# S5 branch: joint output projection for both halves of a channel block, with scratch tiles re-divided among tags

A Trainium2 kernel in Tile, reviewed for correctness before it was run.

## The reference

~~~python
import math
import jax, jax.numpy as jnp
from jax import lax
import numpy as np
D_MODEL = 2048
BATCH = 1
SEQ = 256
DEPTH = 1
CHUNK = 64
MIX_W = D_MODEL // 2
N_BRANCH = 3
LRU_W = MIX_W
LRU_BLOCKS = 16
LRU_BW = LRU_W // LRU_BLOCKS
CONV_W = 4
LRU_C = 8.0
ATT_HEADS = 8
ATT_HD = MIX_W // ATT_HEADS
ATT_LEFT_CHUNKS = 8
ATT_BAND = (ATT_LEFT_CHUNKS + 1) * CHUNK
MAX_REL = 128
N_REL = 2 * MAX_REL + 1
SSM_W = MIX_W
SSM_GROUP = 16
SSM_G = SSM_W // SSM_GROUP
SSM_P = 64
FFN_HIDDEN = -(-8 * D_MODEL // (3 * 256)) * 256
IN_SPLITS = [LRU_W, LRU_W, MIX_W, MIX_W, MIX_W, SSM_W]
IN_W = sum(IN_SPLITS) + N_BRANCH * D_MODEL
NORM_EPS = 1e-6
MASK_VALUE = -1e30
kernel_name = "hybrid_gated_lru_chunkattn_s5_encoder"
def rmsnorm(x, g):
    xf = x.astype(jnp.float32)
    xf = xf * lax.rsqrt(jnp.mean(xf * xf, axis=-1, keepdims=True) + NORM_EPS)
    return xf.astype(x.dtype) * g
def causal_dwconv(x, w, b):
    s = x.shape[1]
    xp = jnp.pad(x, ((0, 0), (CONV_W - 1, 0), (0, 0)))
    y = b
    for k in range(CONV_W):
        y = y + xp[:, k:k + s] * w[k]
    return y
def _lin_op(e1, e2):
    a1, b1 = e1
    a2, b2 = e2
    return a1 * a2, a2 * b1 + b2
def _complex_lin_op(e1, e2):
    ar1, ai1, br1, bi1 = e1
    ar2, ai2, br2, bi2 = e2
    return (ar2 * ar1 - ai2 * ai1,
            ar2 * ai1 + ai2 * ar1,
            ar2 * br1 - ai2 * bi1 + br2,
            ar2 * bi1 + ai2 * br1 + bi2)
def rg_lru_branch(xin, gate_in, conv_w, conv_b, wa, ba, wx, bx, lam):
    b_, s_, _ = xin.shape
    xc = causal_dwconv(xin, conv_w, conv_b).astype(jnp.float32)
    xb = xc.reshape(b_, s_, LRU_BLOCKS, LRU_BW)
    r = jax.nn.sigmoid(jnp.einsum("bsnk,nkj->bsnj", xb, wa.astype(jnp.float32)).reshape(b_, s_, LRU_W) + ba)
    i = jax.nn.sigmoid(jnp.einsum("bsnk,nkj->bsnj", xb, wx.astype(jnp.float32)).reshape(b_, s_, LRU_W) + bx)
    log_a = -LRU_C * r * jax.nn.softplus(-lam.astype(jnp.float32))
    a = jnp.exp(log_a)
    inp = jnp.sqrt(-jnp.expm1(2.0 * log_a)) * (i * xc)
    h = lax.associative_scan(_lin_op, (a, inp), axis=1)[1]
    return (h * jax.nn.gelu(gate_in.astype(jnp.float32))).astype(xin.dtype)
def chunk_attention_branch(q, k, v, rel_bias):
    b_, s_, _ = q.shape
    n_c = s_ // CHUNK
    qc = q.reshape(b_, n_c, CHUNK, ATT_HEADS, ATT_HD)
    pad = ((0, 0), (ATT_LEFT_CHUNKS, 0), (0, 0), (0, 0), (0, 0))
    kp = jnp.pad(k.reshape(b_, n_c, CHUNK, ATT_HEADS, ATT_HD), pad)
    vp = jnp.pad(v.reshape(b_, n_c, CHUNK, ATT_HEADS, ATT_HD), pad)
    band_idx = jnp.arange(n_c)[:, None] + jnp.arange(ATT_LEFT_CHUNKS + 1)[None, :]
    kb = kp[:, band_idx].reshape(b_, n_c, ATT_BAND, ATT_HEADS, ATT_HD)
    vb = vp[:, band_idx].reshape(b_, n_c, ATT_BAND, ATT_HEADS, ATT_HD)
    scores = jnp.einsum("bcqhd,bckhd->bchqk", qc, kb).astype(jnp.float32) * (ATT_HD ** -0.5)
    q_pos = ATT_LEFT_CHUNKS * CHUNK + jnp.arange(CHUNK)
    k_pos = jnp.arange(ATT_BAND)
    rel = jnp.clip(q_pos[:, None] - k_pos[None, :], -MAX_REL, MAX_REL) + MAX_REL
    bias = rel_bias.astype(jnp.float32)[:, rel]
    key_abs = (jnp.arange(n_c)[:, None] - ATT_LEFT_CHUNKS) * CHUNK + k_pos[None, :]
    valid = key_abs >= 0
    scores = jnp.where(valid[None, :, None, None, :], scores + bias[None, None], MASK_VALUE)
    p = jax.nn.softmax(scores, axis=-1).astype(v.dtype)
    o = jnp.einsum("bchqk,bckhd->bcqhd", p, vb)
    return o.reshape(b_, s_, MIX_W)
def s5_branch(u, a_re, a_im, b_re, b_im, c_re, c_im, d, log_step):
    b_, s_, _ = u.shape
    uf = u.astype(jnp.float32)
    ug = uf.reshape(b_, s_, SSM_G, SSM_GROUP)
    a_re = a_re.astype(jnp.float32)
    a_im = a_im.astype(jnp.float32)
    step = jnp.exp(log_step.astype(jnp.float32))[:, None]
    mag = jnp.exp(a_re * step)
    ang = a_im * step
    lb_re = mag * jnp.cos(ang)
    lb_im = mag * jnp.sin(ang)
    den = a_re * a_re + a_im * a_im
    nr = lb_re - 1.0
    coef_re = (nr * a_re + lb_im * a_im) / den
    coef_im = (lb_im * a_re - nr * a_im) / den
    b_re = b_re.astype(jnp.float32)
    b_im = b_im.astype(jnp.float32)
    bb_re = coef_re[..., None] * b_re - coef_im[..., None] * b_im
    bb_im = coef_re[..., None] * b_im + coef_im[..., None] * b_re
    bu_re = jnp.einsum("bsgh,gph->bsgp", ug, bb_re)
    bu_im = jnp.einsum("bsgh,gph->bsgp", ug, bb_im)
    ar = jnp.broadcast_to(lb_re, bu_re.shape)
    ai = jnp.broadcast_to(lb_im, bu_re.shape)
    _, _, xs_re, xs_im = lax.associative_scan(_complex_lin_op, (ar, ai, bu_re, bu_im), axis=1)
    y = (jnp.einsum("bsgp,ghp->bsgh", xs_re, c_re.astype(jnp.float32))
         - jnp.einsum("bsgp,ghp->bsgh", xs_im, c_im.astype(jnp.float32)))
    y = y.reshape(b_, s_, SSM_W) + d.astype(jnp.float32) * uf
    return y.astype(u.dtype)
def setup_inputs(seed: int = 0) -> dict:
    key = jax.random.key(seed)
    ks = jax.random.split(key, 32)
    f32 = jnp.float32
    def nrm(k, shape, scale):
        return jax.random.normal(k, shape, f32) * scale
    u_lam = jax.random.uniform(ks[8], (DEPTH, LRU_W), f32, 0.9, 0.999)
    p_lam = u_lam ** (1.0 / LRU_C)
    lru_lambda = jnp.log(p_lam) - jnp.log1p(-p_lam)
    n_idx = jnp.arange(SSM_P, dtype=f32)
    return {
        "x": nrm(ks[0], (BATCH, SEQ, D_MODEL), 1.0),
        "norm_mix_g": 1.0 + nrm(ks[1], (DEPTH, D_MODEL), 0.01),
        "w_in": nrm(ks[2], (DEPTH, D_MODEL, IN_W), D_MODEL ** -0.5),
        "gate_bias": nrm(ks[3], (DEPTH, N_BRANCH, D_MODEL), 0.01),
        "lru_conv_w": nrm(ks[4], (DEPTH, CONV_W, LRU_W), CONV_W ** -0.5),
        "lru_conv_b": nrm(ks[5], (DEPTH, LRU_W), 0.01),
        "lru_wa": nrm(ks[6], (DEPTH, LRU_BLOCKS, LRU_BW, LRU_BW), LRU_BW ** -0.5),
        "lru_ba": nrm(ks[7], (DEPTH, LRU_W), 0.01),
        "lru_wx": nrm(ks[9], (DEPTH, LRU_BLOCKS, LRU_BW, LRU_BW), LRU_BW ** -0.5),
        "lru_bx": nrm(ks[10], (DEPTH, LRU_W), 0.01),
        "lru_lambda": lru_lambda,
        "attn_rel_bias": nrm(ks[11], (DEPTH, ATT_HEADS, N_REL), 0.1),
        "ssm_a_re": -0.5 + nrm(ks[12], (DEPTH, SSM_G, SSM_P), 0.01),
        "ssm_a_im": math.pi * n_idx + nrm(ks[13], (DEPTH, SSM_G, SSM_P), 0.01),
        "ssm_b_re": nrm(ks[14], (DEPTH, SSM_G, SSM_P, SSM_GROUP), (2 * SSM_GROUP) ** -0.5),
        "ssm_b_im": nrm(ks[15], (DEPTH, SSM_G, SSM_P, SSM_GROUP), (2 * SSM_GROUP) ** -0.5),
        "ssm_c_re": nrm(ks[16], (DEPTH, SSM_G, SSM_GROUP, SSM_P), (2 * SSM_P) ** -0.5),
        "ssm_c_im": nrm(ks[17], (DEPTH, SSM_G, SSM_GROUP, SSM_P), (2 * SSM_P) ** -0.5),
        "ssm_d": nrm(ks[18], (DEPTH, SSM_W), 1.0),
        "ssm_log_step": jax.random.uniform(ks[19], (DEPTH, SSM_G), f32, math.log(1e-3), math.log(1e-1)),
        "ssm_w_glu": nrm(ks[20], (DEPTH, SSM_W, D_MODEL), SSM_W ** -0.5),
        "w_branch": nrm(ks[21], (DEPTH, N_BRANCH, MIX_W, D_MODEL), MIX_W ** -0.5),
        "w_out": nrm(ks[22], (DEPTH, D_MODEL, D_MODEL), D_MODEL ** -0.5),
        "norm_ffn_g": 1.0 + nrm(ks[23], (DEPTH, D_MODEL), 0.01),
        "w_ffn_gate": nrm(ks[24], (DEPTH, D_MODEL, FFN_HIDDEN), D_MODEL ** -0.5),
        "w_ffn_up": nrm(ks[25], (DEPTH, D_MODEL, FFN_HIDDEN), D_MODEL ** -0.5),
        "w_ffn_down": nrm(ks[26], (DEPTH, FFN_HIDDEN, D_MODEL), FFN_HIDDEN ** -0.5),
        "norm_final_g": 1.0 + nrm(ks[27], (D_MODEL,), 0.01),
    }
def reference(x, norm_mix_g, w_in, gate_bias, lru_conv_w, lru_conv_b, lru_wa, lru_ba, lru_wx, lru_bx,
              lru_lambda, attn_rel_bias, ssm_a_re, ssm_a_im, ssm_b_re, ssm_b_im, ssm_c_re, ssm_c_im,
              ssm_d, ssm_log_step, ssm_w_glu, w_branch, w_out, norm_ffn_g, w_ffn_gate, w_ffn_up,
              w_ffn_down, norm_final_g):
    b_, s_, _ = x.shape
    split_pts = [int(p) for p in np.cumsum(IN_SPLITS)]
    for l in range(DEPTH):
        h = rmsnorm(x, norm_mix_g[l])
        proj = h @ w_in[l]
        lru_x, lru_gate, q, k, v, ssm_u, gates = jnp.split(proj, split_pts, axis=-1)
        y_a = rg_lru_branch(lru_x, lru_gate, lru_conv_w[l], lru_conv_b[l], lru_wa[l], lru_ba[l],
                            lru_wx[l], lru_bx[l], lru_lambda[l])
        y_b = chunk_attention_branch(q, k, v, attn_rel_bias[l])
        y_c = jax.nn.gelu(s5_branch(ssm_u, ssm_a_re[l], ssm_a_im[l], ssm_b_re[l], ssm_b_im[l],
                                    ssm_c_re[l], ssm_c_im[l], ssm_d[l], ssm_log_step[l]))
        br_a = y_a @ w_branch[l, 0]
        br_b = y_b @ w_branch[l, 1]
        br_c = (y_c @ w_branch[l, 2]) * jax.nn.sigmoid(y_c @ ssm_w_glu[l])
        g = jax.nn.sigmoid(gates.reshape(b_, s_, N_BRANCH, D_MODEL) + gate_bias[l])
        merged = g[:, :, 0] * br_a + g[:, :, 1] * br_b + g[:, :, 2] * br_c
        x = x + merged @ w_out[l]
        h = rmsnorm(x, norm_ffn_g[l])
        x = x + (jax.nn.silu(h @ w_ffn_gate[l]) * (h @ w_ffn_up[l])) @ w_ffn_down[l]
    return rmsnorm(x, norm_final_g)
_drawn_inputs = setup_inputs
def setup_inputs(seed=0):
    import zlib
    import numpy as np
    out = dict(_drawn_inputs(seed))
    spreads = {}
    factors = {'norm_mix_g': 8.0,
     'gate_bias': 31.213,
     'lru_conv_b': 3.714,
     'lru_ba': 45.801,
     'lru_bx': 39.039,
     'attn_rel_bias': 7.154,
     'ssm_a_re': 64.0,
     'ssm_a_im': 38.312,
     'ssm_b_re': 54.408,
     'ssm_b_im': 53.864,
     'ssm_c_re': 54.36,
     'ssm_c_im': 53.856,
     'ssm_log_step': 39.808,
     'norm_ffn_g': 36.806,
     'norm_final_g': 31.872}
    for name, (base, spread) in spreads.items():
        noise = np.random.default_rng([zlib.crc32(name.encode()), seed]).standard_normal(out[name].shape)
        drawn = base * np.exp(spread * noise) if base else spread * noise
        out[name] = __import__('jax').numpy.asarray(drawn.astype(out[name].dtype))
    for name, factor in factors.items():
        out[name] = (out[name] * factor).astype(out[name].dtype)
    return out
~~~

## The kernel before

This version passed the check below.

Parts that the change does not touch are left out, as marked.

~~~python
import math
from contextlib import ExitStack
import numpy as np
import concourse.bass as bass
import concourse.tile as tile
from concourse import mybir
from concourse._compat import with_exitstack
F32 = mybir.dt.float32
F32R = mybir.dt.float32r
BF16 = mybir.dt.bfloat16
I32 = mybir.dt.int32
AF = mybir.ActivationFunctionType
ALU = mybir.AluOpType
AX = mybir.AxisListType
P = 128
S = 256
D = 2048
KT = D // P
MW = 1024
HID = 5632
NH = 8
EPS = 1e-6
MASK = -1e30
UK = 2
PRIO = 400
LOOK = 2
HOLD = 2
HBUF = 7
BUDGET = 1.45
WARM = 10
MAGIC = 12582912.0
# ... lines 32 to 34 left out
TWO_PI = 2.0 * math.pi
# ... lines 36 to 38 left out
SIN_S = 6.283185005187988
RB_EXT = 384
C_ID = 0
C_IOTA = 128
C_BM = 384
C_CM = 386
C_HPI = 390
C_TINY = 391
C_N = 392
R_G2, R_CW, R_CB, R_BA, R_BX, R_LAM, R_D = 0, 16, 48, 56, 64, 72, 80
R_N = 88
@with_exitstack
# ... lines 51 to 56 left out
):
    nc = tc.nc
    vec, act, pe = nc.vector, nc.scalar, nc.tensor
    x, out, w_in, w_glu, w_out = x[0], out[0], w_in[0], ssm_w_glu[0], w_out[0]
    w_gate, w_up, w_down = w_ffn_gate[0], w_ffn_up[0], w_ffn_down[0]
    const = ctx.enter_context(tc.tile_pool(name="const", bufs=1))
    wp = ctx.enter_context(tc.tile_pool(name="wp", bufs=3))
    big = ctx.enter_context(tc.tile_pool(name="big", bufs=1))
    tp = ctx.enter_context(tc.tile_pool(name="tp", bufs=2))
    pm = ctx.enter_context(tc.tile_pool(name="pm", bufs=4, space=bass.MemoryType.PSUM))
    ps = ctx.enter_context(tc.tile_pool(name="ps", bufs=4, space=bass.MemoryType.PSUM))
    def sm(name):
        return ps.tile([P, 512], F32, tag="sm", name=name)
    xa = big.tile([P, 2, D], F32, tag="A", name="xa")
    cst = const.tile([P, C_N], F32, name="cst")
    g1r = const.tile([KT, P], F32, name="g1r")
# ... lines 73 to 75 left out
    warm = tp.tile([P, 512], BF16, tag="t", name="warm")
    wsc = const.tile([P, 1], F32, name="wsc")
    nc.gpsimd.memset(warm, 0.0)
    nc.gpsimd.memset(wsc, 1.0)
    act.activation(wsc, wsc, AF.Sqrt)
    wps = sm("warm_ps")
    for _ in range(WARM):
        pe.matmul(wps, warm[:, :P], warm, start=True, stop=True)
    ident = cst[:, C_ID:C_ID + P]
    iota = cst[:, C_IOTA:C_IOTA + S]
    g1 = const.tile([P, KT], F32, name="g1")
    with tc.high_priority(offset=2 * PRIO):
        tps = sm("g1_ps")
        pe.transpose(tps[:, :KT], g1r, ident[:KT, :KT])
        vec.tensor_copy(g1, tps[:, :KT])
    prm = const.tile([P, R_N], F32, name="prm")
    def load_params():
        act.dma_start(cst[:, P:], consts[:, P:])
        prm_r = const.tile([P, P], F32, name="prm_r")
        act.dma_start(prm_r[R_G2:R_G2 + 16], norm_ffn_g[0].rearrange("(k p) -> k p", p=P))
        act.dma_start(prm_r[R_CW:R_CW + 32], lru_conv_w[0].rearrange("c (k p) -> (c k) p", p=P))
        for r0, src in ((R_CB, lru_conv_b), (R_BA, lru_ba), (R_BX, lru_bx), (R_LAM, lru_lambda), (R_D, ssm_d)):
            act.dma_start(prm_r[r0:r0 + 8], src[0].rearrange("(k p) -> k p", p=P))
        tps = sm("prm_ps")
        pe.transpose(tps[:, :R_N], prm_r[:R_N, :], ident[:R_N, :R_N])
        vec.tensor_copy(prm, tps[:, :R_N])
    def split(dst_hi, dst_lo, src, scale=None):
        if scale is None:
# ... lines 104 to 117 left out
    def expacc(dst, src, pool, tag):
        n = src.shape[-1]
        xc, kf, r = (pool.tile([P, n], F32, tag=f"{tag}{i}", name=f"{tag}{i}") for i in range(3))
        ki = pool.tile([P, n], I32, tag=f"{tag}3", name=f"{tag}3")
# ... lines 122 to 134 left out
    def add_job(src, kt, c0, body, pre=None):
        for k0 in range(0, kt, UK):
            steps.append((src, k0, c0, body, kt, pre if k0 == 0 else None))
    def load_unit(st, idx):
        src, k0, c0, _, _, _ = st
        raw = wp.tile([P, UK, 512], F32, tag="raw", name="raw", bufs=3)
# ... lines 141 to 144 left out
        for kk in range(UK):
# ... lines 146 to 149 left out
            else:
                hi = wp.tile([P, 512], F32R, tag="hi", name="hi", bufs=HBUF)
                lo = wp.tile([P, 512], F32R, tag="lo", name="lo", bufs=HBUF)
            split(hi, lo, raw[:, kk, :])
            parts.append((hi, lo))
        return parts
    def as_body(get_x, evac):
        acc = {}
        def body(k0, kt, parts):
            xh, xl = get_x()
            if k0 == 0:
                for h in range(2):
                    acc[h] = pm.tile([P, 512], F32, tag="mm", name="mm")
            for kk, (hi, lo) in enumerate(parts):
                k = k0 + kk
                for h in range(2):
                    hs = slice(h * P, (h + 1) * P)
                    pe.matmul(acc[h], xh[:, k, hs], hi, start=k == 0, stop=False)
                    pe.matmul(acc[h], xh[:, k, hs], lo, start=False, stop=False)
                    pe.matmul(acc[h], xl[:, k, hs], hi, start=False, stop=k == kt - 1)
            if k0 + UK == kt:
                evac(acc)
# ... lines 172 to 175 left out
    def run_steps(bg, budget):
        while state["done"] < len(steps):
            while state["loaded"] < min(len(steps), state["done"] + LOOK + 1):
                with tc.high_priority(offset=PRIO):
                    if state["loaded"] in on_load:
                        on_load[state["loaded"]]()
                    queue.append(load_unit(steps[state["loaded"]], state["loaded"]))
                state["loaded"] += 1
            src, k0, c0, body, kt, pre = steps[state["done"]]
            if pre is not None:
                pre()
            if state["done"] in on_step:
                on_step[state["done"]]()
            parts = queue.pop(0)
            late = deferred[:]
            deferred.clear()
# ... lines 192 to 196 left out
    xth = big.tile([P, KT, S], F32R, tag="TH", name="xth")
    xtl = big.tile([P, KT, S], F32R, tag="TL", name="xtl")
    def transpose_tokens(src, kt0, name):
        t = sm(name)
        for i in range(2):
            for h in range(2):
                pe.transpose(t[:, i * S + h * P:i * S + (h + 1) * P], src(h, kt0 + i), ident)
        return t
    def load_x(c):
# ... lines 206 to 216 left out
    mx = mix.enter_context(tc.tile_pool(name="mx", bufs=1))
    ss = const.tile([P, 2], F32, name="ss")
    scr = const.tile([P, 4], F32, name="scr")
    rstd = const.tile([P, 2], F32, name="rstd")
    ssx = const.tile([P, 2, 2], F32, name="ssx")
    def x_square(i):
        h, q = divmod(i, 2)
        junk = mx.tile([P, MW], F32, tag=f"y{i % 2}", name="junk")
# ... lines 225 to 228 left out
    u = mx.tile([P, NH, 2, P], F32, name="u")
    yt = {}
    O_LX, O_LG, O_Q, O_K, O_V, O_U, O_G = 0, 1024, 2048, 3072, 4096, 5120, 6144
# ... lines 232 to 234 left out
    def fm_evac(name, dst):
        def evac(acc):
            t = tp.tile([P, 2, 512], F32, tag="t", name="tm")
            for h in range(2):
                act.activation(t[:, h, :], acc[h], AF.Identity, scale=rstd[:, h:h + 1])
            def late():
# ... lines 241 to 243 left out
                ready.add(name)
            deferred.append(late)
        return evac
    for hf in range(2):
# ... lines 248 to 254 left out
    def lru_tiles(hf):
        def pre():
            xp = mx.tile([P, 4, S + 3], F32, tag="m4", name="xp", bufs=5)
# ... lines 258 to 260 left out
    def gate_tile(hf):
        def pre():
            lru[hf][1] = mx.tile([P, 4, S + 3], F32, tag="m4", name="gt", bufs=5)
# ... lines 264 to 269 left out
    def gate_jobs(br):
        def pre():
            if br == 0:
                merged[0] = big.tile([P, 2, D], F32, tag="B", name="merged")
                gb[br] = merged[0]
            else:
                gb[br] = big.tile([P, 2, D], F32, tag="A", name=f"gb{br}")
            act.dma_start(gb[br][:, 0, :], gate_bias[0, br].partition_broadcast(P))
        for n in range(4):
            cs = slice(n * 512, (n + 1) * 512)
            def evac(acc, cs=cs):
                g = gb[br]
# ... lines 282 to 285 left out
    def branch_jobs(br, need):
        for n in range(4):
            cs = slice(n * 512, (n + 1) * 512)
            pre = (lambda: drain(need)) if n == 0 else None
            get = lambda: yt[br]
            if br == 2:
                tg = {}
                def evac_glu(acc, tg=tg):
                    t = tp.tile([P, 2, 512], F32, tag="t", name="tg")
# ... lines 295 to 299 left out
            def evac(acc, n=n, cs=cs, tg=tg if br == 2 else None):
# ... lines 301 to 312 left out
                if br == 2:
                    deferred.append(lambda: merged_transposes(n))
            add_job(w_branch[0, br], NH, n * 512, as_body(get, evac), pre)
    mt = {}
    def merged_transposes(n):
        if n == 0:
            mt[0] = (big.tile([P, KT, S], F32R, tag="TH", name="mth"), big.tile([P, KT, S], F32R, tag="TL", name="mtl"))
# ... lines 320 to 327 left out
    def qkv_tile(nm, hf):
        def pre():
            if nm == "v":
                qkv[nm, hf] = mx.tile([P, 2, 512], F32, tag="m4", name="v", bufs=5)
            else:
                qkv[nm, hf] = mx.tile([P, 4, S], F32, tag="m4", name=nm, bufs=5)
# ... lines 334 to 347 left out
    def gen_lru():
        lam = prm[:, R_LAM:R_LAM + 8]
        lp = const.tile([P, 9, 8], F32, name="lp")
        ab, e, s, s2, pl, sp2, sp4n, hba, hbx = (lp[:, i, :] for i in range(9))
# ... lines 352 to 364 left out
        vec.tensor_scalar(sp4n, pl, -4.0, None, ALU.mult)
        vec.tensor_scalar(hba, prm[:, R_BA:R_BA + 8], 0.5, None, ALU.mult)
        vec.tensor_scalar(hbx, prm[:, R_BX:R_BX + 8], 0.5, None, ALU.mult)
        yield 3.0
        for hf in range(2):
            while not (f"lx{hf}" in ready and f"lg{hf}" in ready):
                yield None
            if hf == 0:
                yt[0] = tuple(mx.tile([P, NH, S], F32R, tag=f"y{i}", name=f"ya{i}") for i in range(2))
                lt = big.tile([P, 4, 4, S], F32, tag="A", name="lt")
            xp, gt = lru[hf]
            bd = mx.tile([P, 2, 4, P], F32, tag="bd", name="bd")
# ... lines 377 to 383 left out
            xc = mx.tile([P, 4, S + 3], F32, tag="m4", name="xc", bufs=5)[:, :, :S]
            t1, t2, t3, t4 = (lt[:, i] for i in range(4))
            for m in range(4):
                j = 4 * hf + m
                def col(r):
                    return prm[:, r + j:r + j + 1]
                vec.tensor_scalar(xc[:, m, :], xp[:, m, 0:S], col(R_CW), col(R_CB), ALU.mult, ALU.add)
                for c in range(1, 4):
# ... lines 392 to 395 left out
            for m in range(4):
                j = 4 * hf + m
                pr = sm("lru_ps")
                pe.matmul(pr[:, :S], bd[:, 0, m, :], xc[:, m, :], start=True, stop=True)
                pe.matmul(pr[:, S:], bd[:, 1, m, :], xc[:, m, :], start=True, stop=True)
                act.activation(t1[:, m, :], pr[:, :S], AF.Tanh, bias=hba[:, j:j + 1], scale=0.5)
                act.activation(t2[:, m, :], pr[:, S:], AF.Tanh, bias=hbx[:, j:j + 1], scale=0.5)
# ... lines 403 to 429 left out
            for m in (0, 2):
                ms = slice(4 * hf + m, 4 * hf + m + 2)
                split(yt[0][0][:, ms, :], yt[0][1][:, ms, :], t3[:, m:m + 2])
            yield 1.1
    def gen_att():
        while "k0" not in ready:
            yield None
        rbs = mx.tile([NH, RB_EXT], F32, tag="pt", name="rbs", bufs=2)
# ... lines 438 to 441 left out
        yield 1.0
        first = True
        for hf in range(2):
            while not all(f"{n}{hf}" in ready for n in "qkv"):
                yield None
            if first:
                yt[1] = tuple(mx.tile([P, NH, S], F32R, tag=f"y{i}", name=f"yb{i}") for i in range(2))
                first = False
            q, k, v = (qkv[n, hf] for n in "qkv")
            bt = mx.tile([P, 2, 4, P], F32, tag="bd", name="bt")
            for i in range(2):
                a = scratch[4 * hf:4 * hf + 4, 1 + P * i:2 + P * i]
                act.dma_start(bt[:, i], bass.AP(tensor=a.tensor, offset=a.offset, ap=[[1, P], [RB_EXT, 4], [1, P]]))
            vec.memset(bt[0:64, 0, :, 0:64], MASK)
            for pr in range(2):
                s = mx.tile([P, 2, 384], F32, tag="s", name="s", bufs=2)
                st = mx.tile([P, 3, 2, 2], F32, tag="st", name="st", bufs=2)
                for i in range(2):
                    m = 2 * pr + i
                    h = 4 * hf + m
                    sp = sm("sc_ps")
                    pe.matmul(sp[:, 0:P], q[:, m, 0:P], k[:, m, 0:P], start=True, stop=True)
                    pe.matmul(sp[:, P:3 * P], q[:, m, P:], k[:, m, :], start=True, stop=True)
                    sv = sp[:, :384].rearrange("p (a b) -> p a b", a=3)
                    dv = s[:, i, :].rearrange("p (a b) -> p a b", a=3)
                    b0 = bt[:, 0, m, ::-1].unsqueeze(1).to_broadcast([P, 2, P])
                    sc = P ** -0.5
                    vec.scalar_tensor_tensor(dv[:, 0::2, :], sv[:, 0::2, :], sc, b0, ALU.mult, ALU.add)
                    vec.scalar_tensor_tensor(dv[:, 1, :], sv[:, 1, :], sc, bt[:, 1, m, ::-1], ALU.mult, ALU.add)
                yield 1.1
                vec.tensor_reduce(st[:, 0, 0, :], s[:, :, 0:P], AX.X, ALU.max)
                vec.tensor_reduce(st[:, 0, 1, :], s[:, :, P:], AX.X, ALU.max)
                vec.tensor_scalar(st[:, 0], st[:, 0], -1.0, None, ALU.mult)
                for i in range(2):
                    for w, cs in ((0, slice(0, P)), (1, slice(P, 384))):
                        act.activation(s[:, i, cs], s[:, i, cs], AF.Exp, bias=st[:, 0, w, i:i + 1],
                                       accum_out=st[:, 1, w, i:i + 1])
                vec.reciprocal(st[:, 2], st[:, 1])
                yield 0.6
                for i in range(2):
                    for w, cs in ((0, slice(0, P)), (1, slice(P, 384))):
                        vec.tensor_scalar(s[:, i, cs], s[:, i, cs], st[:, 2, w, i:i + 1], None, ALU.mult)
                yield -0.7
                pts = []
                for i in range(2):
                    tps = sm("pt_ps")
                    for b in range(3):
                        pe.transpose(tps[:, b * P:(b + 1) * P], s[:, i, b * P:(b + 1) * P], ident)
                    pt = mx.tile([P, 384], F32, tag="pt", name="pt", bufs=2)
                    act.copy(pt, tps[:, :384])
                    pts.append(pt)
                yield -0.1
                for i in range(2):
                    m = 2 * pr + i
                    h = 4 * hf + m
                    pt = pts[i]
                    op = sm("o_ps")
                    vs = slice(m * P, (m + 1) * P)
                    pe.matmul(op[:, 0:P], v[:, 0, vs], pt[:, 0:P], start=True, stop=True)
                    pe.matmul(op[:, P:S], v[:, 0, vs], pt[:, P:2 * P], start=True, stop=False)
                    pe.matmul(op[:, P:S], v[:, 1, vs], pt[:, 2 * P:], start=False, stop=True)
                    split(yt[1][0][:, h, :], yt[1][1][:, h, :], op[:, :S])
                yield 0.7
    def gen_s5():
        rows = mx.tile([32, 3, P], F32, tag="s", name="s5rows", bufs=2)
        act.dma_start(rows[:, 0, :], ssm_a_re[0].rearrange("(j g) p -> j (g p)", g=2))
        act.dma_start(rows[:, 1, :], ssm_a_im[0].rearrange("(j g) p -> j (g p)", g=2))
        lsr = mx.tile([32, 2], F32, name="s5ls")
        act.dma_start(lsr, ssm_log_step[0].rearrange("(j g) -> j g", g=2))
        br = mx.tile([P, 2, 32, 16], F32, tag="y0", name="s5b")
        for i, w in enumerate((ssm_b_re, ssm_b_im)):
            act.dma_start(br[:, i], w[0].rearrange("g p h -> (g p) h").rearrange("(j q) h -> q j h", q=P))
        vec.tensor_copy(rows[:, 2, :].rearrange("j (g p) -> j g p", g=2), lsr.unsqueeze(2).to_broadcast([32, 2, 64]))
        tps = sm("s5p_ps")
        for i in range(3):
            pe.transpose(tps[:, 32 * i:32 * i + 32], rows[:, i, :], ident[:32, :32])
        sp = mx.tile([P, 12, 32], F32, name="s5par")
        a_re, a_im, ls, mag, f, cre, cim, w0, w1, w2, w3, w4 = (sp[:, i, :] for i in range(12))
        vec.tensor_copy(sp[:, 0:3, :], tps[:, :96].rearrange("p (a b) -> p a b", a=3))
        expacc(ls, ls, const, "eb")
        yield 1.5
        vec.tensor_mul(w0, a_re, ls)
        expacc(mag, w0, const, "eb")
        vec.tensor_mul(w0, a_im, ls)
        vec.tensor_scalar(w1, w0, 1.0 / TWO_PI, MAGIC, ALU.mult, ALU.add)
        vec.tensor_scalar(w1, w1, MAGIC, None, ALU.subtract)
        for c in (PI_C1, PI_C2, PI_C3):
            vec.scalar_tensor_tensor(w0, w1, -c, w0, ALU.mult, ALU.add)
        vec.tensor_scalar(f, w0, 1.0 / TWO_PI, None, ALU.mult)
        vec.tensor_scalar(w1, f, MAGIC, None, ALU.add)
        vec.scalar_tensor_tensor(f, w1, MAGIC, f, ALU.subtract, ALU.subtract)
        vec.tensor_scalar(f, f, -1.0, None, ALU.mult)
        hpi = cst[:, C_HPI:C_HPI + 1]
        act.activation(w1, f, AF.Abs)
        act.activation(w0, f, AF.Sin, scale=SIN_S)
        act.activation(w1, w1, AF.Sin, bias=hpi, scale=-SIN_S)
        yield 2.5
        vec.tensor_mul(w0, w0, mag)
        vec.tensor_mul(w1, w1, mag)
        vec.tensor_scalar(w1, w1, 1.0, None, ALU.subtract)
        vec.tensor_mul(w2, a_re, a_re)
        vec.tensor_mul(w3, a_im, a_im)
        vec.tensor_add(w2, w2, w3)
        vec.reciprocal(w2, w2)
        vec.tensor_mul(w3, w1, a_re)
        vec.tensor_mul(w4, w0, a_im)
        vec.tensor_add(w3, w3, w4)
        vec.tensor_mul(cre, w3, w2)
        vec.tensor_mul(w3, w0, a_re)
        vec.tensor_mul(w4, w1, a_im)
        vec.tensor_sub(w3, w3, w4)
        vec.tensor_mul(cim, w3, w2)
        yield 1.5
        bb = mx.tile([P, 2, 32, 16], F32, name="s5bb")
        bt = mx.tile([P, 2, 32, 16], F32, tag="y1", name="s5bt")
        cb = [c.unsqueeze(2).to_broadcast([P, 32, 16]) for c in (cre, cim)]
        vec.tensor_mul(bb[:, 0], br[:, 0], cb[0])
        vec.tensor_mul(bt[:, 0], br[:, 1], cb[1])
        vec.tensor_sub(bb[:, 0], bb[:, 0], bt[:, 0])
        yield 1.8
        vec.tensor_mul(bb[:, 1], br[:, 1], cb[0])
        vec.tensor_mul(bt[:, 1], br[:, 0], cb[1])
        vec.tensor_add(bb[:, 1], bb[:, 1], bt[:, 1])
        yield 1.8
        pend = []
        for b in range(8):
            while f"u{b // 4}" not in ready:
                yield None
            cr = mx.tile([P, 2, 64], F32, tag="cr", name="cr", bufs=2)
            for i, w in enumerate((ssm_c_re, ssm_c_im)):
                act.dma_start(cr[:, i, :], w[0].rearrange("g h p -> (g h) p")[b * P:(b + 1) * P])
            bx = mx.tile([P, 2, 4, 2, 16], F32, tag="bx", name="bx")
            cx = mx.tile([P, 2, 2, 64], F32, tag="pt", name="cx", bufs=2)
            bm = cst[:, C_BM:C_BM + 2].unsqueeze(1).unsqueeze(3).to_broadcast([P, 4, 2, 16])
            cm = cst[:, C_CM:C_CM + 4].rearrange("p (a b) -> p a b", a=2).unsqueeze(3).to_broadcast([P, 2, 2, 64])
            for i in range(2):
                vec.tensor_mul(bx[:, i], bb[:, i, 4 * b:4 * b + 4, :].unsqueeze(2).to_broadcast([P, 4, 2, 16]), bm)
            vec.tensor_mul(cx, cr.unsqueeze(2).to_broadcast([P, 2, 2, 64]), cm)
            yield -0.9
            tpb, tpu = sm("s5b_ps"), sm("s5u_ps")
            for i in range(2):
                pe.transpose(tpb[:, i * P:(i + 1) * P], bx[:, i].rearrange("p a b c -> p (a b c)"), ident)
                pe.transpose(tpb[:, (2 + i) * P:(3 + i) * P], cx[:, i].rearrange("p a b -> p (a b)"), ident)
                pe.transpose(tpu[:, i * P:(i + 1) * P], u[:, b, i, :], ident)
            ct = mx.tile([P, 2, P], F32, tag="ct", name="ct")
            uf = mx.tile([P, S], F32, tag="uf", name="uf")
            bu = mx.tile([P, 2, 2, S], F32R, tag="sA", name="bu")
            act.copy(ct, tpb[:, S:].rearrange("p (a b) -> p a b", a=2))
            act.copy(uf, tpu[:, :S])
            split(bu[:, 0, 0], bu[:, 1, 0], tpb[:, :S])
            split(bu[:, 0, 1], bu[:, 1, 1], tpu[:, :S])
            yield -0.7
            bc = mx.tile([P, 4, 2, S], F32R, tag="bc", name="bc")
            buf = bu.bitcast(F32)
            for jj in range(4):
                r = slice(32 * jj, 32 * jj + 32)
                for k in range(3):
                    d = slice(32 * k, 32 * k + 32)
                    if k == 0:
                        act.copy(bc[d, jj], buf[r, 0])
                    else:
                        act.copy(bc[d, jj, 0], buf[r, k // 2, 0])
                        act.copy(bc[d, jj, 1], buf[r, k % 2, 1])
                if jj % 2 == 1:
                    yield 0.0 if jj == 1 else -0.1
            yb = u[:, b].rearrange("p a b -> p (a b)")
            for sb in range(2):
                j0 = 4 * b + 2 * sb
                q = mx.tile([P, 2, S], F32, tag="sq", name="sq")
                w = mx.tile([P, 2, S], F32, tag="sw", name="sw")
                cs_, sn = (mx.tile([P, 2, S], F32, tag=f"tab{i}", name=f"tab{i}") for i in range(2))
                for i in range(2):
                    act.activation(q[:, i, :], iota, AF.Identity, scale=f[:, j0 + i:j0 + i + 1])
                vec.tensor_scalar(w, q, MAGIC, None, ALU.add)
                vec.scalar_tensor_tensor(q, w, MAGIC, q, ALU.subtract, ALU.subtract)
                act.activation(w, q, AF.Abs)
                act.activation(sn, q, AF.Sin, scale=-SIN_S)
                act.activation(cs_, w, AF.Sin, bias=hpi, scale=-SIN_S)
                pr, pi = sm("bu_re"), sm("bu_im")
                for i in range(2):
                    jj = 2 * sb + i
                    pe.matmul(pr[:, i * S:(i + 1) * S], bc[:96, jj, 0, :P], bc[:96, jj, 1, :], start=True, stop=True)
                    pe.matmul(pi[:, i * S:(i + 1) * S], bc[:96, jj, 0, P:], bc[:96, jj, 1, :], start=True, stop=True)
                yield -1.4
                if pend:
                    pend.pop()()
                    yield 0.3
                ma, mb = (mx.tile([P, 2, 2, S], F32, tag=t, name=t) for t in ("sA", "sB"))
                m1, m2, m3, m4 = ma[:, 0], ma[:, 1], mb[:, 0], mb[:, 1]
                prv, piv = (t.rearrange("p (a b) -> p a b", a=2) for t in (pr, pi))
                vec.tensor_mul(m1, cs_, prv)
                vec.tensor_mul(m4, sn, prv)
                vec.tensor_mul(m2, sn, piv)
                vec.tensor_mul(m3, cs_, piv)
                yield 2.4
                vec.tensor_add(m1, m1, m2)
                vec.tensor_sub(m3, m3, m4)
                for i in range(2):
                    mg = mag[:, j0 + i:j0 + i + 1].to_broadcast([P, S])
                    vec.tensor_tensor_scan(m2[:, i, :], mg, m1[:, i, :], 0.0, ALU.mult, ALU.add)
                    vec.tensor_tensor_scan(m4[:, i, :], mg, m3[:, i, :], 0.0, ALU.mult, ALU.add)
                yield 2.4
                vec.tensor_mul(m1, cs_, m2)
                vec.tensor_mul(m3, sn, m4)
                vec.tensor_sub(m1, m1, m3)
                yield 1.8
                vec.tensor_mul(m2, sn, m2)
                vec.tensor_mul(m4, cs_, m4)
                vec.tensor_add(m2, m2, m4)
                def out_part(b=b, sb=sb, m1=m1, m2=m2, ct=ct, uf=uf, yb=yb):
                    yp = sm("y_ps")
                    for i in range(2):
                        jj = 2 * sb + i
                        rs = slice(32 * jj, 32 * jj + 32)
                        pe.matmul(yp[rs, :S], ct[:, 0, rs], m1[:, i, :], start=True, stop=False)
                        pe.matmul(yp[rs, :S], ct[:, 1, rs], m2[:, i, :], start=False, stop=True)
                    rr = slice(64 * sb, 64 * sb + 64)
                    vec.scalar_tensor_tensor(yb[rr], uf[rr], prm[rr, R_D + b:R_D + b + 1], yp[rr, :S],
                                             ALU.mult, ALU.add)
                pend.append(out_part)
                yield 1.8
                if sb == 1:
                    yield -0.1
                    pend.pop()()
                    yield 0.3
    def gen_yc():
        uf = u.rearrange("p a h b -> p (a h b)")
        act.activation(uf, uf, AF.Gelu_apprx_tanh)
        yt[2] = tuple(mx.tile([P, NH, S], F32R, tag=f"y{i}", name=f"yc{i}") for i in range(2))
        for hf in range(2):
            hs = slice(4 * hf, 4 * hf + 4)
            split(yt[2][0][:, hs, :], yt[2][1][:, hs, :], u[:, hs].rearrange("p a h b -> p a (h b)"))
            yield 1.1
    bgs = {"lru": gen_lru(), "att": gen_att(), "s5": gen_s5()}
    credit = [0.0]
    held_back = {}
    def bg_mix(budget):
        if state["done"] < 10:
            return
        credit[0] = min(credit[0] + budget, 4.0)
        while credit[0] > 0:
            for name in ("lru", "att", "s5"):
                if name not in bgs or held_back.get(name, 0) > state["done"]:
                    continue
                c = next(bgs[name], "end")
                if c == "end":
                    del bgs[name]
                    continue
                if c is None or c < 0:
                    held_back[name] = state["done"] + (1 if c is None else HOLD)
                if c is not None:
                    credit[0] -= abs(c)
                    break
            else:
                return
    def drain(name):
        if name in bgs:
            for _ in bgs[name]:
                pass
            del bgs[name]
        if name == "s5":
            for _ in gen_yc():
                pass
    for c in range(8):
        on_load[c] = lambda c=c: load_x(c)
        on_step[c] = lambda c=c: prep_x(c)
    def norm_and_params():
        prep_x(7)
        for i in range(4):
            x_square(i)
        load_params()
    on_step[7] = norm_and_params
    run_steps(bg_mix, BUDGET)
    mix.close()
    fp = ctx.enter_context(tc.tile_pool(name="fp", bufs=1))
    x2 = big.tile([P, 2, D], F32, tag="A", name="x2")
    act.dma_start(x2, x.rearrange("(h p) d -> p h d", p=P))
    h2h = fp.tile([P, KT, S], F32R, tag="h2h", name="h2h")
    h2l = fp.tile([P, KT, S], F32R, tag="h2l", name="h2l")
    ss4 = const.tile([P, 2, 4], F32, name="ss4")
    rstd2 = const.tile([P, 2], F32, name="rstd2")
    for n in range(4):
        cs = slice(n * 512, (n + 1) * 512)
        def evac(acc, n=n, cs=cs):
            for h in range(2):
                vec.scalar_tensor_tensor(x2[:, h, cs], acc[h], 0.5, x2[:, h, cs], ALU.mult, ALU.add)
            def late():
                for k0 in (4 * n, 4 * n + 2):
                    t = transpose_tokens(lambda h, k: x2[:, h, k * P:(k + 1) * P], k0, "h2_ps")
                    for i in range(2):
                        split(h2h[:, k0 + i, :], h2l[:, k0 + i, :], t[:, i * S:(i + 1) * S],
                              prm[:, R_G2 + k0 + i:R_G2 + k0 + i + 1])
            deferred.append(late)
            sq = tp.tile([P, 2, 512], F32, tag="t", name="sq")
            for h in range(2):
                act.activation(sq[:, h, :], x2[:, h, cs], AF.Square, accum_out=ss4[:, h, n:n + 1])
            if n == 3:
                vec.tensor_reduce(ss, ss4, AX.X, ALU.add)
                rstd_of(rstd2, ss, scr)
        add_job(w_out, KT, n * 512, as_body(lambda: mt[0], evac))
    gf = big.tile([P, 2, D], F32, tag="B", name="gf")
    act.dma_start(gf[:, 0, :], norm_final_g.partition_broadcast(P))
    sq3 = const.tile([P, 2, 4], F32, name="sq3")
    at = {}
    parts = ((0, 6), (6, 11))
    def ffn_up(part, n, n0):
        sg = {}
        def evac_gate(acc):
            t = fp.tile([P, 2, 512], F32, tag="sg", name="sg", bufs=2)
            for h in range(2):
                act.activation(t[:, h, :], acc[h], AF.Silu, scale=rstd2[:, h:h + 1])
            sg[0] = t
        def evac_up(acc):
            if n == n0:
                at[part] = tuple(fp.tile([P, 24, S], F32R, tag=f"at{i}", name=f"at{i}") for i in range(2))
            t = sg[0]
            for h in range(2):
                vec.scalar_tensor_tensor(t[:, h, :], acc[h], rstd2[:, h:h + 1], t[:, h, :], ALU.mult, ALU.mult)
            kb = 4 * (n - n0)
            def late():
                for k0 in (0, 2):
                    tt = transpose_tokens(lambda h, k: t[:, h, k * P:(k + 1) * P], k0, "at_ps")
                    v = tt.rearrange("p (k s) -> p k s", k=2)
                    split(at[part][0][:, kb + k0:kb + k0 + 2, :], at[part][1][:, kb + k0:kb + k0 + 2, :], v)
            deferred.append(late)
        add_job(w_gate, KT, n * 512, as_body(lambda: (h2h, h2l), evac_gate))
        add_job(w_up, KT, n * 512, as_body(lambda: (h2h, h2l), evac_up))
    for part, (n0, n1) in enumerate(parts):
        for n in range(n0, n1):
            ffn_up(part, n, n0)
        for c in range(4):
            cs = slice(c * 512, (c + 1) * 512)
            src, kt = w_down[n0 * 512:n1 * 512], 4 * (n1 - n0)
            if part == 1 and c == 3:
                break
            def evac(acc, part=part, c=c, cs=cs):
                for h in range(2):
                    vec.tensor_add(x2[:, h, cs], x2[:, h, cs], acc[h])
                    if part == 1:
                        sq = tp.tile([P, 2, 512], F32, tag="t", name="sq")
                        act.activation(sq[:, 0, :], x2[:, h, cs], AF.Square, accum_out=sq3[:, h, c:c + 1])
                        vec.tensor_mul(x2[:, h, cs], x2[:, h, cs], gf[:, 0, cs])
                        if c == 2:
                            vec.tensor_reduce(sq3[:, h, 3:4], sq3[:, h, 0:3], AX.X, ALU.add)
                            vec.tensor_scalar(sq3[:, h, 3:4], sq3[:, h, 3:4], 1.0 / D, EPS, ALU.mult, ALU.add)
            add_job(src, kt, c * 512, as_body(lambda part=part: at[part], evac))
    rstd3 = const.tile([P, 2], F32, name="rstd3")
    scr3 = const.tile([P, 2, 3], F32, name="scr3")
# ... lines 790 to 792 left out
    def resident(i, kk):
        q = i // n_res
        if i % n_res == 0 and kk == 0:
            pool, tags = ((big, ("TH", "TL")), (fp, ("h2h", "h2l")))[q]
            held.append(tuple(pool.tile([P, 8, 512], F32R, tag=t, name="res") for t in tags))
# ... lines 798 to 800 left out
    units = []
    cs = slice(1536, 2048)
    def finish(h, acc):
        xv = x2[:, h, cs]
        vec.tensor_add(xv, xv, acc)
        sq = tp.tile([P, 2, 512], F32, tag="t", name="sq")
        v, t, w = (scr3[:, h, i:i + 1] for i in range(3))
        act.activation(sq[:, 0, :], xv, AF.Square, accum_out=v)
        r = rstd3[:, h:h + 1]
        fin = tp.tile([P, 512], F32, tag="t", name="fin")
# ... lines 811 to 825 left out
    def last_body(k0, kt, parts):
# ... lines 827 to 832 left out
        for h, k in todo:
            if k == 0:
                last_acc[h] = pm.tile([P, 512], F32, tag="mm", name="mm")
            hi, lo = units[k]
            hs = slice(h * P, (h + 1) * P)
            pe.matmul(last_acc[h], ah[:, k, hs], hi, start=k == 0, stop=False)
            pe.matmul(last_acc[h], ah[:, k, hs], lo, start=False, stop=False)
            pe.matmul(last_acc[h], al[:, k, hs], hi, start=False, stop=k == kt - 1)
            if k == kt - 1:
                finish(h, last_acc[h])
# ... lines 843 to 845 left out
_INS = ["x", "norm_mix_g", "w_in", "gate_bias", "lru_conv_w", "lru_conv_b", "lru_wa", "lru_ba", "lru_wx", "lru_bx",
# ... lines 847 to 861 left out
def kernel(**inputs):
    import concourse.bacc as _bacc
    import concourse.tile as _tile
    from concourse.bass_utils import run_bass_kernel_spmd as _run
    nc = _bacc.Bacc("TRN2", target_bir_lowering=False, num_devices=1)
    arrays, args = {}, []
    for name in _INS + ["consts"]:
        a = _consts() if name == "consts" else np.ascontiguousarray(inputs[name])
        arrays[f"in_{name}"] = a
        args.append(nc.dram_tensor(f"in_{name}", a.shape, mybir.dt.from_np(a.dtype), kind="ExternalInput").ap())
    args.append(nc.dram_tensor("out_0", (1, S, D), F32, kind="ExternalOutput").ap())
    with _tile.TileContext(nc, schedule_with_timeline_sim=True) as tc:
        trunk(tc, *args)
    r = _run(nc, [arrays], core_ids=[0])
    return r.results[0]["out_0"]
~~~

## The change

The change drops the deferred `out_part` closures and computes the S5 output projection once per block `b`, over all 128 channels, after both halves have been scanned. The eight projection matmuls are ordered with the real parts first and the imaginary parts second, so neighbouring matmuls fall in different 32-column strips of the array. One `scalar_tensor_tensor` then replaces two half-height ones. To keep both halves' results alive, tag `sA` gets two buffers, paid for by placing the phase scratch `q` and `w` in the `sB` slot.

~~~diff
--- before.py
+++ after.py
@@ -562,9 +562,8 @@
         vec.tensor_mul(bb[:, 1], br[:, 1], cb[0])
         vec.tensor_mul(bt[:, 1], br[:, 0], cb[1])
         vec.tensor_add(bb[:, 1], bb[:, 1], bt[:, 1])
         yield 1.8
-        pend = []
         for b in range(8):
             while f"u{b // 4}" not in ready:
                 yield None
             cr = mx.tile([P, 2, 64], F32, tag="cr", name="cr", bufs=2)
@@ -584,9 +583,9 @@
                 pe.transpose(tpb[:, (2 + i) * P:(3 + i) * P], cx[:, i].rearrange("p a b -> p (a b)"), ident)
                 pe.transpose(tpu[:, i * P:(i + 1) * P], u[:, b, i, :], ident)
             ct = mx.tile([P, 2, P], F32, tag="ct", name="ct")
             uf = mx.tile([P, S], F32, tag="uf", name="uf")
-            bu = mx.tile([P, 2, 2, S], F32R, tag="sA", name="bu")
+            bu = mx.tile([P, 2, 2, S], F32R, tag="sA", name="bu", bufs=2)
             act.copy(ct, tpb[:, S:].rearrange("p (a b) -> p a b", a=2))
             act.copy(uf, tpu[:, :S])
             split(bu[:, 0, 0], bu[:, 1, 0], tpb[:, :S])
             split(bu[:, 0, 1], bu[:, 1, 1], tpu[:, :S])
@@ -604,12 +603,13 @@
                         act.copy(bc[d, jj, 1], buf[r, k % 2, 1])
                 if jj % 2 == 1:
                     yield 0.0 if jj == 1 else -0.1
             yb = u[:, b].rearrange("p a b -> p (a b)")
+            ys = []
             for sb in range(2):
                 j0 = 4 * b + 2 * sb
-                q = mx.tile([P, 2, S], F32, tag="sq", name="sq")
-                w = mx.tile([P, 2, S], F32, tag="sw", name="sw")
+                qw = mx.tile([P, 2, 2, S], F32, tag="sB", name="qw")
+                q, w = qw[:, 0], qw[:, 1]
                 cs_, sn = (mx.tile([P, 2, S], F32, tag=f"tab{i}", name=f"tab{i}") for i in range(2))
                 for i in range(2):
                     act.activation(q[:, i, :], iota, AF.Identity, scale=f[:, j0 + i:j0 + i + 1])
                 vec.tensor_scalar(w, q, MAGIC, None, ALU.add)
@@ -622,12 +622,10 @@
                     jj = 2 * sb + i
                     pe.matmul(pr[:, i * S:(i + 1) * S], bc[:96, jj, 0, :P], bc[:96, jj, 1, :], start=True, stop=True)
                     pe.matmul(pi[:, i * S:(i + 1) * S], bc[:96, jj, 0, P:], bc[:96, jj, 1, :], start=True, stop=True)
                 yield -1.4
-                if pend:
-                    pend.pop()()
-                    yield 0.3
-                ma, mb = (mx.tile([P, 2, 2, S], F32, tag=t, name=t) for t in ("sA", "sB"))
+                ma = mx.tile([P, 2, 2, S], F32, tag="sA", name="sA", bufs=2)
+                mb = mx.tile([P, 2, 2, S], F32, tag="sB", name="sB")
                 m1, m2, m3, m4 = ma[:, 0], ma[:, 1], mb[:, 0], mb[:, 1]
                 prv, piv = (t.rearrange("p (a b) -> p a b", a=2) for t in (pr, pi))
                 vec.tensor_mul(m1, cs_, prv)
                 vec.tensor_mul(m4, sn, prv)
@@ -647,24 +645,19 @@
                 yield 1.8
                 vec.tensor_mul(m2, sn, m2)
                 vec.tensor_mul(m4, cs_, m4)
                 vec.tensor_add(m2, m2, m4)
-                def out_part(b=b, sb=sb, m1=m1, m2=m2, ct=ct, uf=uf, yb=yb):
-                    yp = sm("y_ps")
-                    for i in range(2):
-                        jj = 2 * sb + i
-                        rs = slice(32 * jj, 32 * jj + 32)
-                        pe.matmul(yp[rs, :S], ct[:, 0, rs], m1[:, i, :], start=True, stop=False)
-                        pe.matmul(yp[rs, :S], ct[:, 1, rs], m2[:, i, :], start=False, stop=True)
-                    rr = slice(64 * sb, 64 * sb + 64)
-                    vec.scalar_tensor_tensor(yb[rr], uf[rr], prm[rr, R_D + b:R_D + b + 1], yp[rr, :S],
-                                             ALU.mult, ALU.add)
-                pend.append(out_part)
+                ys.append((m1, m2))
                 yield 1.8
-                if sb == 1:
-                    yield -0.1
-                    pend.pop()()
-                    yield 0.3
+            yield -0.1
+            yp = sm("y_ps")
+            for part in range(2):
+                for jj in range(4):
+                    rs = slice(32 * jj, 32 * jj + 32)
+                    pe.matmul(yp[rs, :S], ct[:, part, rs], ys[jj // 2][part][:, jj % 2, :],
+                              start=part == 0, stop=part == 1)
+            vec.scalar_tensor_tensor(yb, uf, prm[:, R_D + b:R_D + b + 1], yp[:, :S], ALU.mult, ALU.add)
+            yield 0.3
     def gen_yc():
         uf = u.rearrange("p a h b -> p (a h b)")
         act.activation(uf, uf, AF.Gelu_apprx_tanh)
         yt[2] = tuple(mx.tile([P, NH, S], F32R, tag=f"y{i}", name=f"yc{i}") for i in range(2))
~~~

## The check

The check is the build for the chip, then a run in the instruction-level simulator with its race detector on. The run must end, and the outputs must be finite and agree with the reference within bounds. The ways it can end:

A. it passes
B. a data race: two accesses to the same memory (SBUF, PSUM or DRAM) that nothing orders, a PSUM bank conflict among them
C. a semaphore race: a wait that different increments can meet, or an increment or clear that is not ordered with a wait and can change what the wait sees
D. deadlock or hang: instructions wait on each other for ever, whether the build finds the cycle, the simulator stops, or the run times out
E. NaN or inf turns up in an output or on the way
F. wrong values: finite, but they differ from the reference by more than the check allows
G. a read of memory that was never written or still holds another tile's data, or an access out of bounds
H. the build refuses the kernel: no space, an operand or instruction that the hardware rules do not allow, or a check of the builder such as low-precision accumulation
I. the chip stops the program with an error

## The review, before the run

**SBUF space.** Before, `sA` and `sB` took 4 KiB per partition each (2·2·256·4), and `sq` and `sw` took 2 KiB each, 12 KiB in all. Now `sA` takes 2 × 4 KiB and `sB` 4 KiB, again 12 KiB. Both users of `sA` say `bufs=2`; both users of `sB` take the pool's default of 1. Safe.

**Slots of `sA`.** First writes per block come in the order `bu`, `ma` (sb 0), `ma` (sb 1).
- At the write of the second `ma`, the first is still live because `ys.append((m1, m2))` feeds the late matmuls.
- `bu` is dead by then: its last readers are the `act.copy(bc[...], buf[...])` lines. Two live tiles fit two slots.
- The next block's `bu` needs a slot held by an `ma`. Its last reader is a `y_ps` matmul, earlier in the code than that `bu`. No cycle.

**Slots of `sB`.** The order is `qw`, `mb`, `qw`, `mb`.
- `qw` is last read by the two `AF.Sin` activations, which precede the first write to `mb` (`vec.tensor_mul(m4, sn, prv)`).
- `mb` holds `m3` and `m4`. Their last reads are `vec.tensor_sub(m1, m1, m3)` and `vec.tensor_add(m2, m2, m4)`, both before the next `qw`. Neither is kept in `ys`.
- The merge costs overlap, since the next tables wait for the vector engine. It costs no correctness.

**Tables, `bc`, `ct`, `uf`.** These remain single-buffered, and every reader in block `b` precedes the writer in block `b+1`. `ct` and `uf` live until the final projection, as they did for the old second half. Safe.

**PSUM slots.** `sm` has four. In code order `pr` and `pi` stay live over `yield -1.4`. Previously `y_ps` could be opened while they were live, making three. Now it opens after both are consumed, so pressure falls. It also precedes the next `tpb` and `tpu`, so the chain `tpb` → `bu` → `ma` release → `y_ps` closes without a cycle.

**Accumulation in `yp`: the place that deserves the least trust.** Four groups are now open at once in one bank. The order is start on jj 0, 1, 2, 3, then accumulate on jj 0, 1, 2, 3.
- If a start cleared the bits of the whole bank over all partitions, jj 0–2 would lose their real part.
- The Trainium skill's PSUM page says a start clears the bank only on the 32-partition quadrants the matmul writes, and calls groups in different quadrants independent.
- Here `rs = slice(32 * jj, 32 * jj + 32)` is exactly one aligned quadrant. The start on jj 3 touches partitions 96–127 only.
- The second pass therefore finds the bits of columns 0–255 set in its own quadrant and adds. All 128 partitions are written before the vector engine reads `yp[:, :S]`.
- The old code wrote the same four output strips, so the tile positions are already proven.

**Indices.** `ys[jj // 2][part][:, jj % 2, :]` gives `m1` for part 0 and `m2` for part 1, at the old `i` of half `sb`. It pairs with `ct[:, part, rs]`, as before.

**Final vector operation.** `yb`, `uf`, `prm[:, R_D + b:...]` and `yp` all start at partition 0, with shapes [128, 256] and a [128, 1] scalar. Only one tensor input is in PSUM. `u[:, b]` is overwritten after its transposes have been read, as before.

**Ordering.** Tile generates the waits for vector writes of `m1` and `m2` against the PE reads, for PE against the vector read of `yp`, and for slot reuse. The code adds no manual semaphore.

**Pacing.** Each block has one fewer `yield 0.3`, 2.4 credits over eight blocks. This may slightly move the interleaving with `lru` and `att`, which share tags such as `pt`, `s` and `y0`/`y1`. The `drain(need)` calls still force completion before use, and the pacing leaves S5's own order unchanged.

**Numerics.** The products and the real-then-imaginary sum per output are the same as before. No new dtype enters.

Chances: A 91%, B 1%, C 0.5%, D 2.5%, E 0.5%, F 2%, G 0.5%, H 1.5%, I 0.5%.

Forecast: A

## The result

The version passed the check. It also gave the right result on a Trainium2 chip.

## An earlier try

An earlier version of this change was refused by the build:

~~~text
ValueError: Not enough space for pool "mx" with 94.96875 kb per partition, max_allocated=0 in MemoryType.SB. There was 91.6875 kb per partition left
  Pool allocated at kernel.py:217
  line 867, in kernel: trunk(tc, *args)
~~~

From that version to this one:

~~~diff
--- before.py
+++ after.py
@@ -601,20 +601,20 @@
                     else:
                         act.copy(bc[d, jj, 0], buf[r, k // 2, 0])
                         act.copy(bc[d, jj, 1], buf[r, k % 2, 1])
                 if jj % 2 == 1:
                     yield 0.0 if jj == 1 else -0.1
             yb = u[:, b].rearrange("p a b -> p (a b)")
             ys = []
             for sb in range(2):
                 j0 = 4 * b + 2 * sb
-                q = mx.tile([P, 2, S], F32, tag="sq", name="sq")
-                w = mx.tile([P, 2, S], F32, tag="sw", name="sw")
+                qw = mx.tile([P, 2, 2, S], F32, tag="sB", name="qw")
+                q, w = qw[:, 0], qw[:, 1]
                 cs_, sn = (mx.tile([P, 2, S], F32, tag=f"tab{i}", name=f"tab{i}") for i in range(2))
                 for i in range(2):
                     act.activation(q[:, i, :], iota, AF.Identity, scale=f[:, j0 + i:j0 + i + 1])
                 vec.tensor_scalar(w, q, MAGIC, None, ALU.add)
                 vec.scalar_tensor_tensor(q, w, MAGIC, q, ALU.subtract, ALU.subtract)
                 act.activation(w, q, AF.Abs)
                 act.activation(sn, q, AF.Sin, scale=-SIN_S)
                 act.activation(cs_, w, AF.Sin, bias=hpi, scale=-SIN_S)
                 pr, pi = sm("bu_re"), sm("bu_im")
~~~

## Which parts matter

Each of these was run through the same check:

- the change without its part at lines 588 to 588 (from `bu = mx.tile([P, 2, 2, S], F32R, tag="sA", name="bu")`) of the kernel before: was refused by the build ("AssertionError: In a pool, same tags must have the same bufs, align_bytes and offset, but bufs 2 != 1 or align_bytes 32 != 32 or offset None != None for sA /   line 707, in trunk: run_steps(bg_mix, BUDGET) /   line 196, in run_steps: bg(budget)")

## Why

**Two results held at once.** The joint projection reads `ys[jj // 2][part][:, jj % 2, :]` only after both halves are scanned, so both `ma` tiles must be live together. Within a block, tag `sA` is first written as `bu`, then `ma` of half 0, then `ma` of half 1.

The last reads of `bu` are the `act.copy(bc[...], buf[...])` lines, which stand before the `sb` loop. Two slots are therefore enough. The next block's `bu` takes a slot whose last reader is a `y_ps` matmul, and that matmul stands earlier in the code, so no cycle forms.

With one slot, the second `ma` would be the waiter, at `vec.tensor_mul(m1, cs_, prv)`. The holder would be the first `ma`, whose last reader is a projection matmul later in the code. That block of matmuls also needs the second `ma`, so the wait could not end (not run).

The run that left out `bufs=2` on `bu` does not test this. The build refused it because "same tags must have the same bufs". It shows that both statements of `sA` must agree, and nothing more.

**Space.** The earlier try kept `sq` and `sw` beside the doubled `sA`. The build asked for 94.96875 kb with 91.6875 kb left. Moving `q` and `w` into the `sB` slot removes two tiles of 2·256·4 bytes, 4 kb together. That leaves 90.96875 kb, about 0.7 kb under the limit, which is the same total as the kernel before.

**Sharing `sB`.** The order is `qw`, `mb`, `qw`, `mb`. The last reads of `qw` are the two `AF.Sin` activations. They precede `vec.tensor_mul(m4, sn, prv)`, the first write to `mb`. The last read of `mb` is `vec.tensor_add(m2, m2, m4)`, which precedes the next `qw`. The kept pair `(m1, m2)` lies wholly in `ma`. Had `ys` kept a view of `mb`, the next `qw` would have needed a slot still awaiting the projection (not run).

**Four open groups in one bank.** The old closure finished each strip's two matmuls before starting the next strip. The new loop starts all four strips and then accumulates into all four. The Trainium skill's PSUM page says a starting matmul clears the bits of the bank only on the 32-partition quadrants it writes. `rs = slice(32 * jj, 32 * jj + 32)` is exactly one quadrant, so no start touches another strip's bits.

Two groups sharing a quadrant of this bank at different columns would break this. On the chip the second start would clear the first group's bits, and the first group's imaginary part would then replace its real part without an error (not run).

**Completeness of `yp`.** All eight matmuls and the `scalar_tensor_tensor` that reads `yp[:, :S]` stand between `yield -0.1` and `yield 0.3`, so no other generator's code is traced between them. The four strips cover all 128 partitions and 256 columns, and each output keeps its real-then-imaginary order. `ys = []` stands inside the loop over `b`. Placed outside it, `ys[0]` and `ys[1]` would stay block 0's tiles (not run).

**Not settled.** No run shows whether the change is faster, or what the tighter chain through `sB` costs. No run isolates the matmul order.

## On a chip

The simulator's handling of the written-bits in PSUM need not match silicon when four groups are open in one bank. Here the version also gave the right result on a Trainium2 chip, which agrees with the per-quadrant clearing that the Trainium skill's PSUM page reports as measured on trn2. Nothing shown gives timing on the chip.

## The review in hindsight

The forecast was right. The deciding step was on the accumulation: "Here `rs = slice(32 * jj, 32 * jj + 32)` is exactly one aligned quadrant." That closed the main new hardware question, since four groups had not been open together before.

The space count also held. "12 KiB in all" before and "again 12 KiB" after agrees with the earlier try: by the same count it went 4 kb over that sum, and it was refused. Noting that "Both users of `sA` say `bufs=2`" covered the rule that the left-out part ran into.

One small flaw is in the paragraph on tables: "every reader in block `b` precedes the writer in block `b+1`". The tiles `tab0` and `tab1` are renewed in each half, so the trip to check was from `sb` 0 to `sb` 1. It is safe there too, because `vec.tensor_mul(m4, cs_, m4)` reads the table before the next half's `act.activation(sn, q, AF.Sin, scale=-SIN_S)` in code order.

## What to carry to other kernels

When a change delays a consumer so that several results live at once, list the first writes of each shared tag in code order and count the live tiles against `bufs`. Then add up the pool: here one extra 4 kb slot was refused until another 4 kb was given back, and every tile of a tag had to state the same `bufs`. When matmuls of several accumulation groups, each opened by its own start, are interleaved in one bank on trn2, check that each group has its own 32-partition quadrants, because a start clears the bank's bits on every quadrant it writes.
